# A change to a kernel

A Trainium2 kernel in Tile for eight cores. Each change is traced through the code before it is run; then its result is given, and at the end why.

## The reference

~~~python
import math
import jax, jax.numpy as jnp
from jax import lax
import numpy as np
D_MODEL = 4096
BATCH = 1
SEQ = 256
DEPTH = 1
CHUNK = 64
Q_BLOCK = 128
HEAD_DIM = 128
ATTN_WIDTH = D_MODEL // 2
ATTN_HEADS = ATTN_WIDTH // HEAD_DIM
RNN_WIDTH = D_MODEL // 2
RNN_BLOCKS = 16
RNN_BLOCK_DIM = RNN_WIDTH // RNN_BLOCKS
CONV_W = 4
RG_C = 8.0
N_BRANCH = 2
EPS = 1e-6
IN_SPLITS = (ATTN_WIDTH, ATTN_WIDTH, ATTN_WIDTH, ATTN_WIDTH, ATTN_HEADS, RNN_WIDTH, RNN_WIDTH)
IN_COLS = sum(IN_SPLITS)
kernel_name = "hybrid_fox_rglru_gated_merge"
def _rms(xf, eps=EPS):
    return xf * lax.rsqrt(jnp.mean(jnp.square(xf), axis=-1, keepdims=True) + eps)
def _split_cols(p):
    idx = np.cumsum(IN_SPLITS)[:-1].tolist()
    return jnp.split(p, idx, axis=-1)
def _forgetting_attention(q, k, v, log_f):
    B, H, S, Dh = q.shape
    n_blocks = S // Q_BLOCK
    scale = 1.0 / math.sqrt(Dh)
    F = jnp.cumsum(log_f, axis=-1)
    k_pos = jnp.arange(S)
    def block(i):
        start = i * Q_BLOCK
        q_blk = lax.dynamic_slice_in_dim(q, start, Q_BLOCK, axis=2)
        F_q = lax.dynamic_slice_in_dim(F, start, Q_BLOCK, axis=2)
        s = jnp.einsum('bhqd,bhkd->bhqk', q_blk, k) * scale
        s = s + (F_q[..., :, None] - F[..., None, :])
        q_pos = start + jnp.arange(Q_BLOCK)
        mask = q_pos[:, None] >= k_pos[None, :]
        s = jnp.where(mask, s, jnp.float32(-1e30))
        p = jax.nn.softmax(s, axis=-1)
        return jnp.einsum('bhqk,bhkd->bhqd', p, v)
    out = lax.map(block, jnp.arange(n_blocks))
    out = jnp.transpose(out, (1, 2, 0, 3, 4)).reshape(B, H, S, Dh)
    return out
def _causal_depthwise_conv(x, w, b):
    S = x.shape[1]
    xp = jnp.pad(x, ((0, 0), (CONV_W - 1, 0), (0, 0)))
    out = b
    for tap in range(CONV_W):
        out = out + xp[:, tap:tap + S, :] * w[tap]
    return out
def _rg_lru(xr, w_rg_a, b_rg_a, w_rg_x, b_rg_x, lru_lambda):
    B, S, W = xr.shape
    xb = xr.reshape(B, S, RNN_BLOCKS, RNN_BLOCK_DIM)
    r = jax.nn.sigmoid(jnp.einsum('bsnd,nde->bsne', xb, w_rg_a).reshape(B, S, W) + b_rg_a)
    i = jax.nn.sigmoid(jnp.einsum('bsnd,nde->bsne', xb, w_rg_x).reshape(B, S, W) + b_rg_x)
    log_a = -RG_C * r * jax.nn.softplus(-lru_lambda)
    a = jnp.exp(log_a)
    mult = jnp.sqrt(-jnp.expm1(2.0 * log_a))
    bx = mult * (i * xr)
    def combine(left, right):
        a_l, b_l = left
        a_r, b_r = right
        return a_l * a_r, a_r * b_l + b_r
    _, h = lax.associative_scan(combine, (a, bx), axis=1)
    return h
def setup_float32(seed: int = 0) -> dict:
    key = jax.random.key(0)
    ks = jax.random.split(key, 24)
    D = D_MODEL
    f32 = jnp.float32
    nrm = lambda k, shape, s: jax.random.normal(k, shape, f32) * s
    x = nrm(ks[0], (BATCH, SEQ, D), 1.0)
    c = nrm(ks[1], (BATCH, D), 1.0)
    w_ada = nrm(ks[2], (D, 3 * D), 0.5 * D ** -0.5)
    b_ada = nrm(ks[3], (3 * D,), 0.02)
    norm_w = 1.0 + nrm(ks[4], (D,), 0.02)
    w_in = nrm(ks[5], (D, IN_COLS), D ** -0.5)
    b_f = 3.0 + nrm(ks[6], (ATTN_HEADS,), 0.5)
    q_norm_w = 1.0 + nrm(ks[7], (HEAD_DIM,), 0.02)
    k_norm_w = 1.0 + nrm(ks[8], (HEAD_DIM,), 0.02)
    conv_w = nrm(ks[9], (CONV_W, RNN_WIDTH), CONV_W ** -0.5)
    conv_b = nrm(ks[10], (RNN_WIDTH,), 0.02)
    w_rg_a = nrm(ks[11], (RNN_BLOCKS, RNN_BLOCK_DIM, RNN_BLOCK_DIM), RNN_BLOCK_DIM ** -0.5)
    b_rg_a = nrm(ks[12], (RNN_WIDTH,), 0.02)
    w_rg_x = nrm(ks[13], (RNN_BLOCKS, RNN_BLOCK_DIM, RNN_BLOCK_DIM), RNN_BLOCK_DIM ** -0.5)
    b_rg_x = nrm(ks[14], (RNN_WIDTH,), 0.02)
    a_base = jax.random.uniform(ks[15], (RNN_WIDTH,), f32, 0.9, 0.999)
    sig_l = a_base ** (1.0 / RG_C)
    lru_lambda = jnp.log(sig_l) - jnp.log1p(-sig_l)
    w_br_attn = nrm(ks[16], (ATTN_WIDTH, D), ATTN_WIDTH ** -0.5)
    w_br_rnn = nrm(ks[17], (RNN_WIDTH, D), RNN_WIDTH ** -0.5)
    w_gate = nrm(ks[18], (D, N_BRANCH * D), D ** -0.5)
    b_gate = nrm(ks[19], (N_BRANCH * D,), 0.02)
    w_out = nrm(ks[20], (D, D), D ** -0.5)
    return {"x": x, "c": c, "w_ada": w_ada, "b_ada": b_ada, "norm_w": norm_w,
            "w_in": w_in, "b_f": b_f, "q_norm_w": q_norm_w, "k_norm_w": k_norm_w,
            "conv_w": conv_w, "conv_b": conv_b, "w_rg_a": w_rg_a, "b_rg_a": b_rg_a,
            "w_rg_x": w_rg_x, "b_rg_x": b_rg_x, "lru_lambda": lru_lambda,
            "w_br_attn": w_br_attn, "w_br_rnn": w_br_rnn, "w_gate": w_gate,
            "b_gate": b_gate, "w_out": w_out}
def reference_float32(x, c, w_ada, b_ada, norm_w, w_in, b_f, q_norm_w, k_norm_w, conv_w, conv_b,
              w_rg_a, b_rg_a, w_rg_x, b_rg_x, lru_lambda, w_br_attn, w_br_rnn, w_gate,
              b_gate, w_out):
    dt = x.dtype
    f32 = jnp.float32
    B, S, D = x.shape
    mod = jnp.dot(jax.nn.silu(c.astype(f32)), w_ada.astype(f32)) + b_ada.astype(f32)
    shift, scale, gate_res = jnp.split(mod, 3, axis=-1)
    for _layer in range(DEPTH):
        h = _rms(x.astype(f32)) * norm_w.astype(f32)
        h = (h * (1.0 + scale[:, None, :]) + shift[:, None, :]).astype(dt)
        proj = jnp.einsum('bsd,de->bse', h, w_in)
        q, k, v, z_a, f_logit, x_r, z_r = _split_cols(proj)
        def heads(t):
            return t.reshape(B, S, ATTN_HEADS, HEAD_DIM).transpose(0, 2, 1, 3).astype(f32)
        qh = _rms(heads(q)) * q_norm_w.astype(f32)
        kh = _rms(heads(k)) * k_norm_w.astype(f32)
        vh = heads(v)
        log_f = jax.nn.log_sigmoid(f_logit.astype(f32) + b_f.astype(f32))
        log_f = jnp.transpose(log_f, (0, 2, 1))
        att = _forgetting_attention(qh, kh, vh, log_f)
        att = att.transpose(0, 2, 1, 3).reshape(B, S, ATTN_WIDTH)
        y_a = (att * jax.nn.silu(z_a.astype(f32))).astype(dt)
        y_a = jnp.einsum('bsw,wd->bsd', y_a, w_br_attn)
        xc = _causal_depthwise_conv(x_r.astype(f32), conv_w.astype(f32), conv_b.astype(f32))
        hr = _rg_lru(xc, w_rg_a.astype(f32), b_rg_a.astype(f32), w_rg_x.astype(f32),
                     b_rg_x.astype(f32), lru_lambda.astype(f32))
        y_r = (hr * jax.nn.silu(z_r.astype(f32))).astype(dt)
        y_r = jnp.einsum('bsw,wd->bsd', y_r, w_br_rnn)
        g = jax.nn.sigmoid(jnp.einsum('bsd,de->bse', h, w_gate).astype(f32) + b_gate.astype(f32))
        g_a, g_r = jnp.split(g, N_BRANCH, axis=-1)
        merged = (g_a * y_a.astype(f32) + g_r * y_r.astype(f32)).astype(dt)
        out = jnp.einsum('bsd,de->bse', merged, w_out)
        x = (x.astype(f32) + gate_res[:, None, :] * out.astype(f32)).astype(dt)
    return x
_drawn_inputs = setup_float32
def setup_float32(seed=0):
    import zlib
    import numpy as np
    out = dict(_drawn_inputs(seed))
    spreads = {}
    factors = {'b_ada': 3.884,
     'norm_w': 8.0,
     'b_f': 6.715,
     'q_norm_w': 8.0,
     'k_norm_w': 8.0,
     'conv_b': 6.569,
     'w_rg_a': 2.871,
     'b_rg_a': 64.0,
     'b_rg_x': 41.322,
     'b_gate': 21.846}
    for name, (base, spread) in spreads.items():
        noise = np.random.default_rng([zlib.crc32(name.encode()), seed]).standard_normal(out[name].shape)
        drawn = base * np.exp(spread * noise) if base else spread * noise
        out[name] = __import__('jax').numpy.asarray(drawn.astype(out[name].dtype))
    for name, factor in factors.items():
        out[name] = (out[name] * factor).astype(out[name].dtype)
    return out
def setup_inputs():
    return {k: jnp.asarray(v).astype(jnp.bfloat16) for k, v in setup_float32(0).items()}
def reference(**inputs):
    out = reference_float32(**{k: v.astype(jnp.float32) for k, v in inputs.items()})
    return jax.tree.map(lambda v: v.astype(jnp.bfloat16), out)
~~~

## The kernel

This version passes the check below. Parts that the changes do not touch are left out, as marked.

~~~python
import math
from concourse import bass, mybir
from concourse.libnrt import PhysicalAddress, logical_to_physical_core_id
AF = mybir.ActivationFunctionType
ALU = mybir.AluOpType
AX = mybir.AxisListType
ET = mybir.EngineType
BF = mybir.dt.bfloat16
F32 = mybir.dt.float32
C8 = ("core_a", "core_b", "hbm")
EPS = 1e-6
GROUPS = [list(range(8))]
# ... lines 13 to 17 left out
        "conv_b": (C8,),
        "w_rg_a": (C8, None, None),
        "b_rg_a": (C8,),
        "w_rg_x": (C8, None, None),
        "b_rg_x": (C8,),
        "lru_lambda": (C8,),
        "w_br_attn": (None, C8),
        "w_br_rnn": (None, C8),
        "w_out": (None, C8),
    }
R_BM, R_NW, R_C, N1 = 0, 64, 96, 128
# ... lines 29 to 35 stand in the diff
        logical_to_physical_core_id(base + r, arm.node_id_4 & 1, trn_type="TRN2") for r in range(8)
    ]
def remote_dst(ap, phys, sem):
    pa = PhysicalAddress.from_phys(phys)
    return bass.Dst(ap, rid=pa.rid, pnc=pa.pnc, write_sem=sem.sem)
def all_gather(tc, cc, sem, src, slot):
    for arm in tc.SwitchCoreId([ET.Pool], n=256):
        rank, cores = chip_cores(arm)
        me = arm.pa.phys
        near = [p for p in cores if p % 8 // 4 == me % 8 // 4]
        far = [p for p in cores if p % 8 // 4 != me % 8 // 4]
        cc.remote_dma_fused([
            bass.RemoteDMATransfer(dma_engine_mask=mask, src=src, dsts=[remote_dst(slot(rank), p, sem) for p in ps])
            for mask, ps in ((NEAR_MASK, near), (FAR_MASK, far))
        ])
def gather_to_first(tc, cc, sem, src, slot, acquire):
    for arm in tc.SwitchCoreId([ET.Pool], n=256):
        rank, cores = chip_cores(arm)
        same = cores[0] % 8 // 4 == arm.pa.phys % 8 // 4
        if rank:
            cc.remote_dma_fused([
                bass.RemoteDMATransfer(dma_engine_mask=0xFFFF if same else FAR_MASK, src=src,
                                       dsts=[remote_dst(slot(rank), cores[0], sem)])
            ])
        else:
            cc.wait_entry_barrier(synchronizes=acquire)
            cc.wait_inc(sem, 3 * 16 + 4 * 8, acquire=acquire)
class Stream:
    def __init__(self, tc, pool, nc, items):
        self.tc, self.pool, self.nc, self.items = tc, pool, nc, items
        self.tiles = {}
        self.pos = 0
        self.last = []
    def fill(self, limit=None):
# ... lines 70 to 76 stand in the diff
                d = self.nc.sync.dma_start(out=dst(v), in_=src, allow_slow_non_contiguous=True)
                self.throttle(d)
                names.append(d)
            self.last.append(names[0])
            self.tiles[key] = v
    def throttle(self, d):
        if len(self.last) >= DEPTH:
            self.tc.add_manual_dep(
                d.ins, self.last[-DEPTH].ins.name,
                mybir.DependencyInfo(mybir.DependencyClass.Sync, mybir.DependencyReason.DATA),
                reason="loads in flight")
    def get(self, key):
        return self.tiles[key]
    def done(self, key):
        del self.tiles[key]
        self.fill()
def kernel(tc, ins, outs):
    nc = tc.nc
    ins = {k: v[tuple(slice(None) for _ in v.shape)] for k, v in ins.items()}
    out = outs[0][:, :, :]
    x = ins["x"]
    w_ada, w_in, w_gate = ins["w_ada"], ins["w_in"], ins["w_gate"]
    b_ada, b_gate = ins["b_ada"], ins["b_gate"]
    with (
        tc.sbuf_pool(name="const", bufs=1) as cp,
        tc.sbuf_pool(name="big", bufs=1) as bigp,
        tc.sbuf_pool(name="tmp", bufs=3) as tp,
        tc.sbuf_pool(name="wts", bufs=WBUFS) as wp,
        tc.psum_pool(name="psum", bufs=1) as pp,
    ):
        ctx = tc.manual_schedule(engines=None)
        ctx.__enter__()
        pid = nc.sync.partition_id()
        def bank(i, dtype=F32):
            return pp.tile([128, 512 if dtype == F32 else 1024], dtype, name=f"b{i}", tag=f"b{i}")
        def mm(o, l, r, start, stop):
            nc.tensor.matmul(o, l, r, start=start, stop=stop, skip_group_check=True)
        rows0 = cp.tile([16, 128], BF, name="rows0")
        rows1 = cp.tile([N1, 128], BF, name="rows1")
# ... lines 116 to 142 stand in the diff
        ld(rows1, R_C, 32, c_flat, nc.gpsimd)
        onesf = cp.tile([128, 128], F32, name="onesf")
        nc.vector.memset(onesf[:], 1.0)
        def flat(k, c):
            return lambda t: t[:, 0:k * c].rearrange("p (k c) -> p k c", k=k)
        whole = lambda v: v
        items = []
        ada_rows = w_ada[bass.ds(pid % 2 * 2048, 2048), :]
        def ada(P):
            col = pid // 4 * 4096 + pid // 2 % 2 * 256 + P * 512
            for g in range(2):
                src = ada_rows[g * 1024:(g + 1) * 1024, bass.ds(col, 256)].rearrange("(k p) c -> p k c", p=128)
                items.append((("m", P, g), flat(8, 256), [(whole, src)]))
        def inB(P):
            src = w_in[P * 512:(P + 1) * 512, :].rearrange("(k p) c -> p k c", p=128)
            items.append((("B", P), lambda t: t[:, 0:2048].rearrange("p (k s c) -> p k s c", s=2, k=4), [
                ((lambda v, s=s: v[:, :, s]), src[:, :, bass.ds(pid * 256 + 8208 + s * 2048, 256)])
                for s in range(2)]))
# ... lines 161 to 184 stand in the diff
        for eh in range(2):
            for nm in ("w_br_rnn", "w_br_attn"):
                for g in range(2):
                    src = ins[nm][g * 1024:(g + 1) * 1024, eh * 256:(eh + 1) * 256].rearrange(
                        "(k p) c -> p k c", p=128)
                    items.append(((nm, eh, g), flat(8, 256), [(whole, src)]))
        for e in range(4):
            v = ins["w_out"].rearrange("(r e p) c -> e p r c", r=8, e=4, p=128)
            for g in range(2):
# ... lines 194 to 201 stand in the diff
        lnh = cp.tile([128, 1], F32, name="lnh")
        nc.vector.memset(lnh[:], math.log(0.5))
        xpad = cp.tile([128, 2, 260], F32, name="xpad")
        nc.vector.memset(xpad[:, :, 0:3], 0.0)
        def silu_c(dst, src):
            nc.scalar.activation(dst, src, AF.Exp, scale=-1.0)
            nc.vector.tensor_scalar(dst, dst, 1e30, 1.0, ALU.min, ALU.add)
            nc.vector.reciprocal(dst, dst)
            nc.vector.tensor_mul(dst, dst, src)
        mps = bank(7)
        def modulation(P, *gs):
            for g in gs or range(2):
                w = W.get(("m", P, g))
                for k in range(8):
                    kc = g * 8 + k
                    for e in range(2):
                        mm(mps[:, 2 * P + e:2 * P + e + 1], w[:, k, e * 128:(e + 1) * 128], cs[:, kc:kc + 1],
                           P == 0 and kc == 0 and e == 0, kc == 15)
                W.done(("m", P, g))
            if g == 0:
                return
            mine = cp.tile([128, 2], F32, name=f"mine{P}")
# ... lines 224 to 241 stand in the diff
        nc.vector.tensor_copy(ch[:], t0[:, 0:16])
        csh = cp.tile([128, 16], F32, name="csh")
        silu_c(csh[:], ch[:])
        cs = cp.tile([128, 16], BF, name="cs")
        nc.vector.tensor_copy(cs[:], csh[:])
        ss = cp.tile([128, 2], F32, name="ss")
        for h in range(2):
            sq = tp.tile([128, 512], BF, name="sq", tag="sq")
            if h:
                nc.vector.scalar_tensor_tensor(sq[:], xres[:, h, :], 1.0, xres[:, h, :], ALU.mult, ALU.mult,
                                               accum_out=ss[:, h:h + 1])
            else:
# ... lines 254 to 271 stand in the diff
        nc.scalar.activation(rstd[:], rstd[:], AF.Exp, scale=-0.5)
        rdiag = cp.tile([128, 256], F32, name="rdiag")
        for h in range(2):
            nc.vector.tensor_scalar(rdiag[:, h * 128:(h + 1) * 128], ident[:], rstd[:, h:h + 1], None, ALU.mult)
        rps_b = bank(4)
        mm(rps_b[:, 0:256], onesf[:], rdiag[:], True, True)
        warm_up(5)
        rstd_b = cp.tile([128, 256], F32, name="rstd_b")
        hT = bigp.tile([128, 32, 256], BF, name="hT", tag="S2")
        def modulate(P):
            rb = rstd_b[:] if P else rps_b[:, 0:256]
            es = cp.tile([128, 4, 2], F32, name=f"es{P}")
            nc.vector.tensor_add(es[:], ev[P][:, :, 0, :], ev[P][:, :, 1, :])
            ef = es[:].rearrange("p (t u) e -> p t (u e)", t=2)
            nc.vector.tensor_add(ef, ef, vec1[:, R_BM:R_BM + 64].rearrange("p (t k) -> p t k", t=2)[
                :, :, 4 * P:4 * P + 4])
            sh = es[:, 0:2, :].rearrange("p u e -> p (u e)")
            am = cp.tile([128, 4], F32, name=f"am{P}")
            nc.vector.scalar_tensor_tensor(am[:], es[:, 2:4, :].rearrange("p u e -> p (u e)"), 1.0,
                                           vec1[:, R_NW + 4 * P:R_NW + 4 * P + 4], ALU.add, ALU.mult)
# ... lines 292 to 298 stand in the diff
        mask = cp.tile([128, 128], BF, name="mask")
        nc.gpsimd.memset(mask[:], 0.0)
        nc.gpsimd.affine_select(out=mask[:], in_=mask[:], pattern=[[-1, 128]], compare_op=ALU.is_ge,
                                fill=-1e30, base=0, channel_multiplier=1)
        tri = cp.tile([128, 256], BF, name="tri")
        nc.gpsimd.memset(tri[:], 1.0)
        nc.gpsimd.affine_select(out=tri[:], in_=tri[:], pattern=[[1, 256]], compare_op=ALU.is_ge,
                                fill=0.0, base=0, channel_multiplier=-1)
        onesb = cp.tile([128, 128], BF, name="onesb")
        nc.vector.memset(onesb[:], 1.0)
        pid_g = nc.gpsimd.partition_id()
        bf_row = cp.tile([1, 2], BF, name="bf_row")
        bgr_row = cp.tile([1, 512], BF, name="bgr_row")
        wrg = cp.tile([128, 4, 128], BF, name="wrg")
        csf = cp.tile([128, 32], F32, name="csf")
        def small_loads():
            g = nc.gpsimd
            ld(rows2, R_GA, 4, b_gate[bass.ds(pid_g * 512, 512)], g)
            ld(rows2, R_GB, 4, b_gate[bass.ds(pid_g * 512 + 4096, 512)], g)
# ... lines 318 to 322 left out
            ld(rows2, R_LM, 2, ins["lru_lambda"], g)
            ld(rows2, R_QN, 1, ins["q_norm_w"], g)
            ld(rows2, R_KN, 1, ins["k_norm_w"], g)
            yield
            g.dma_start(out=bf_row[:], in_=ins["b_f"][None, :])
            g.dma_start(out=bgr_row[:], in_=b_ada[bass.ds(pid_g * 512 + 8192, 512)][None, :])
            yield
            g.dma_start(out=wrg[:, 0:2, :], in_=ins["w_rg_a"].rearrange("n d e -> d n e"))
            g.dma_start(out=wrg[:, 2:4, :], in_=ins["w_rg_x"].rearrange("n d e -> d n e"))
            yield
# ... lines 333 to 339 stand in the diff
                for k in range(4):
                    kc = 4 * P + k
                    for e in range(2):
                        mm(acc[nm][:, e * 256:(e + 1) * 256], w[:, k, s, e * 128:(e + 1) * 128], hT[:, kc, :],
                           kc == 0 and e == 0, kc == 31)
            W.done(("B", P))
        def proj_A(P, *hfs):
            for hf in hfs or range(2):
                w = W.get(("A", P, hf))
                for k in range(2):
                    kc = 4 * P + hf * 2 + k
                    for s, nm in ((1, "k"), (0, "q"), (3, "za")):
                        for e in range(2):
# ... lines 353 to 359 stand in the diff
        sp4 = cp.tile([128, 2], F32, name="sp4")
# ... lines 361 to 373 stand in the diff
            if P == 5:
                mm(mps[:, 64:64 + N2], rows2[:], ident[0:N2, 0:N2], False, True)
                nc.vector.tensor_copy(vec[:], mps[:, 64:64 + N2])
                nc.vector.tensor_scalar(hv[:], vec[:], 0.5, None, ALU.mult)
                lam = vec[:, R_LM:R_LM + 2]
                nc.scalar.activation(spt[:], lam, AF.Abs)
                nc.scalar.activation(spt[:], spt[:], AF.Exp, scale=-1.0)
                nc.scalar.activation(spt[:], spt[:], AF.Ln, bias=1.0)
                nc.vector.tensor_scalar(sp4[:], lam, -1.0, 0.0, ALU.mult, ALU.max)
                nc.vector.tensor_add(sp4[:], sp4[:], spt[:])
                nc.vector.tensor_scalar(sp4[:], sp4[:], 4.0, None, ALU.mult)
                nc.vector.tensor_scalar(nsp4[:], sp4[:], -1.0, None, ALU.mult)
                nc.vector.tensor_scalar(qw[:], vec[:, R_QN:R_QN + 1], 1.0 / math.sqrt(128.0), None, ALU.mult)
            proj_B(P)
            if P == 7:
# ... lines 389 to 395 stand in the diff
        def silu2(i, nm):
            nc.scalar.activation(sz[:, i, :], acc[nm][:], AF.Tanh, scale=0.5)
            nc.vector.scalar_tensor_tensor(sz[:, i, :], sz[:, i, :], 1.0, acc[nm][:], ALU.add, ALU.mult)
        nc.scalar.copy(xpad[:, :, 3:259], acc["xr"][:].rearrange("p (n s) -> p n s", n=2))
        nc.scalar.preload_act_table_set("exp_and_others")
        for n in range(2):
            nc.vector.tensor_scalar(xc[:, n, :], xpad[:, n, 3:259], vec[:, R_CW + 6 + n:R_CW + 7 + n],
                                    vec[:, R_CB + n:R_CB + n + 1], ALU.mult, ALU.add)
        for t in (2, 1, 0):
            for n in range(2):
                nc.vector.scalar_tensor_tensor(xc[:, n, :], xpad[:, n, t:t + 256],
                                               vec[:, R_CW + 2 * t + n:R_CW + 2 * t + n + 1], xc[:, n, :],
                                               ALU.mult, ALU.add)
        nc.vector.tensor_copy(xcb[:], xc[:])
# ... lines 410 to 457 stand in the diff
                nc.scalar.activation(tr[:, gi, n, :], rps[gi][:, n * 256:(n + 1) * 256], AF.Tanh, scale=0.5,
                                     bias=hv[:, rb + n:rb + n + 1])
        av = cp.tile([128, 2, 256], F32, name="av")
        tl = cp.tile([128, 2, 256], F32, name="tl")
        for n in range(2):
            nc.scalar.activation(tl[:, n, :], tr[:, 0, n, :], AF.Tanh, scale=sp4[:, n:n + 1], bias=sp4[:, n:n + 1])
        nc.scalar.preload_act_table_set("natural_log_exp_and_others")
        rq = cp.tile([128, 2, 512], F32, name="rq")
        for i in range(2):
            nc.scalar.activation(rq[:, i, :], ssq[i][:], AF.Ln, scale=1.0 / 128, bias=epst[:])
        for i in range(2):
            nc.scalar.activation(rq[:, i, :], rq[:, i, :], AF.Exp, scale=-0.5)
        nc.scalar.activation(az[:], az[:], AF.Exp, scale=-1.0)
        nc.scalar.activation(az[:], az[:], AF.Ln, bias=1.0)
        for n in range(2):
            nc.scalar.activation(av[:, n, :], tr[:, 0, n, :], AF.Exp, scale=nsp4[:, n:n + 1], bias=nsp4[:, n:n + 1])
        qn = cp.tile([128, 512], F32, name="qn")
        kn = cp.tile([128, 512], F32, name="kn")
        nc.vector.scalar_tensor_tensor(qn[:], acc["q"][:], qw[:], rq[:, 0, :], ALU.mult, ALU.mult)
        nc.vector.scalar_tensor_tensor(kn[:], acc["k"][:], vec[:, R_KN:R_KN + 1], rq[:, 1, :], ALU.mult, ALU.mult)
        nc.vector.tensor_add(nlf[:], nlf[:], az[:])
        nlh = cp.tile([128, 4], BF, name="nlh")
# ... lines 480 to 483 left out
        nlfb = cp.tile([128, 2, 4, 128], BF, name="nlfb")
        for t in range(2):
            for i in range(4):
                nc.vector.tensor_scalar(nlfb[:, t, i, :], onesb[:], nll[:, t, i:i + 1], None, ALU.mult)
        m2 = cp.tile([128, 2, 256], F32, name="m2")
        nc.vector.tensor_mul(m2[:], av[:], av[:])
        nc.vector.scalar_tensor_tensor(m2[:], m2[:], 1.0, tl[:], ALU.add, ALU.mult)
        nc.vector.tensor_scalar(m2[:], m2[:], 1e-19, None, ALU.max)
        m2f = m2[:].rearrange("p n s -> p (n s)")
        nc.scalar.activation(m2f, m2f, AF.Ln)
# ... lines 494 to 501 stand in the diff
            s = sc[hh]
            mm(s[:, 0:128], q_[:, 0:128], k_[:, 0:128], True, False)
            mm(s[:, 0:128], ident[:], mask[:], False, False)
            mm(s[:, 256:512], q_[:, 128:256], k_, False, False)
            mm(s[:, 384:512], ident[:], mask[:], False, False)
            for t in range(2):
                mm(s[:, 0:128], nlfb[:, t, hh, :], tri[:, 0:128], False, t == 1)
                mm(s[:, 256:512], nlfb[:, t, hh, :], tri[:], False, False)
                mm(s[:, 384:512], nlfb[:, t, 2 + hh, :], tri[:, 0:128], False, t == 1)
        nm = cp.tile([128, 4], F32, name="nm")
        rsum = cp.tile([128, 4], F32, name="rsum")
        pr = cp.tile([128, 2, 384], BF, name="pr")
        blocks = []
        for hh in range(2):
            for qb in range(2):
                i = hh * 2 + qb
                src = sc[hh][:, 256 * qb:256 * qb + 128 * (qb + 1)]
                dst = pr[:, hh, 128 * qb:128 * qb + 128 * (qb + 1)]
                blocks.append((i, dst))
                nc.vector.tensor_reduce(nm[:, i:i + 1], src, AX.X, ALU.max, negate=True)
                nc.scalar.activation(dst, src, AF.Exp, bias=nm[:, i:i + 1], accum_out=rsum[:, i:i + 1])
# ... lines 523 to 530 stand in the diff
        ya_t = cp.tile([128, 2, 256], BF, name="ya_t")
        for n in range(2):
            nc.vector.tensor_tensor_scan(hs[:, n, :], av[:, n, :], bx[:, n, :], 0.0, ALU.mult, ALU.add)
        nc.vector.scalar_tensor_tensor(yr_t[:], hs[:], 0.5, sz[:, 0, :].rearrange("p (n s) -> p n s", n=2),
                                       ALU.mult, ALU.mult)
        yg = bigp.tile([128, 2, 8, 2, 256], BF, name="yg", tag="S0")
        c2 = tc.collective(replica_groups=GROUPS, shared_outs=[yg[:]], sems=2)
        cc2 = c2.__enter__()
        ptp = bank(2, BF)
        for hh in range(2):
            for b in range(3):
                nc.tensor.transpose(ptp[:, (hh * 3 + b) * 128:(hh * 3 + b + 1) * 128],
                                    pr[:, hh, b * 128:(b + 1) * 128], ident[:])
        pT = cp.tile([128, 2, 384], BF, name="pT")
# ... lines 545 to 554 stand in the diff
            mm(o[:, 0:128], v0, pT[:, hh, 0:128], hh == 0, True)
            mm(o[:, 128:256], v0, pT[:, hh, 128:256], False, False)
            mm(o[:, 128:256], v1, pT[:, hh, 256:384], False, True)
        nc.vector.scalar_tensor_tensor(ya_t[:].rearrange("p n s -> p (n s)"), att[:], 0.5, sz[:, 1, :],
                                       ALU.mult, ALU.mult)
# ... lines 560 to 567 stand in the diff
            w = W.get(("gr", g))
            for k in range(4):
                kc = g * 4 + k
                if kc == 0:
                    nc.vector.tensor_scalar(gacc[:], w[:, k, :], csf[:, 0:1], None, ALU.mult)
                else:
                    nc.vector.scalar_tensor_tensor(gacc[:], w[:, k, :], csf[:, kc:kc + 1], gacc[:],
                                                   ALU.mult, ALU.add)
            W.done(("gr", g))
        for g in range(5):
            res_gate(g)
        ones_row = onesb[0:1, :]
        gb = cp.tile([128, 512], F32, name="gb")
        mgg = bigp.tile([128, 4, 8, 256], BF, name="mgg", tag="S1")
        c3 = tc.collective(replica_groups=GROUPS, shared_outs=[mgg[:]], sems=4)
        cc3 = c3.__enter__()
        for e in range(4):
            bps = bank((1, 3, 0, 7)[e])
            ec = slice(e % 2 * 128, e % 2 * 128 + 128)
            for b, nm_ in enumerate(("w_br_rnn", "w_br_attn")):
                for g in range(2):
                    w = W.get((nm_, e // 2, g))
                    for k in range(8):
                        kc = g * 8 + k
                        mm(bps[:, b * 256:(b + 1) * 256], w[:, k, ec], yg[:, b, kc // 2, kc % 2, :],
                           b == 0 and kc == 0, kc == 15)
                    if e % 2:
                        W.done((nm_, e // 2, g))
            m1 = tp.tile([128, 2, 256], F32, name="m1", tag="sq")
            mg = cp.tile([128, 256], BF, name=f"mg{e}")
            nc.vector.scalar_tensor_tensor(m1[:, 0, :], th[1][:, e, :], 1.0, bps[:, 0:256], ALU.add, ALU.mult)
            nc.vector.scalar_tensor_tensor(m1[:, 1, :], th[0][:, e, :], 1.0, bps[:, 256:512], ALU.add, ALU.mult)
            nc.vector.tensor_add(mg[:], m1[:, 0, :], m1[:, 1, :])
            all_gather(tc, cc3, cc3.sems[e], mg[:], lambda r: mgg[:, e, r])
            if e:
                cc3.wait_inc(cc3.sems[e - 1], 64, acquire=[mgg[:, e - 1]])
            if e < 3:
                res_gate(5 + e)
        cc3.wait_inc(cc3.sems[3], 64, acquire=[mgg[:, 3]])
        c3.__exit__(None, None, None)
        gbp = bank(2)
        mm(gbp[:], onesf[:], gacc[:], True, False)
        mm(gbp[:], ones_row, bgr_row[:], False, True)
        nc.scalar.activation(gb[:], gbp[:], AF.Copy, scale=0.5)
        og = bigp.tile([128, 8192], BF, name="og", tag="S2")
        c4 = tc.collective(replica_groups=GROUPS, shared_outs=[og[:]], sems=3)
        cc4 = c4.__enter__()
        ops = [(0, 0, 512, bank(4)), (1, 0, 256, bank(5)), (1, 256, 256, bank(6))]
        stores = []
        def finish(i):
# ... lines 618 to 621 left out
            dst = og[:, lo:lo + 8 * cn].rearrange("p (r c) -> p r c", r=8)
            nc.vector.tensor_mul(o1[:, 0:cn], ps[:, 0:cn], gb[:, sl])
            nc.vector.tensor_add(dst[:, 0], o1[:, 0:cn], xres[:, h, sl])
            gather_to_first(tc, cc4, cc4.sems[i], dst[:, 0], lambda r: dst[:, r], [dst])
            stores.append((out[0, h * 128:(h + 1) * 128, :].rearrange("p (r c) -> p r c", r=8)[:, :, sl], dst))
        def out_proj(i, *es):
            h, c0, cn, ps = ops[i]
            for e in es:
                for g in range(2):
                    w = W.get(("wo", e, g))
                    for k in range(4):
                        mm(ps[:, 0:cn], mgg[:, e, g * 4 + k, h * 128:(h + 1) * 128],
# ... lines 634 to 637 left out
        for other in tc.Switch({ET.SP: (pid + 7) // 8}, n=2):
# ... lines 639 to 643 left out
~~~

## The check

Each version is built for the chip and then run in the instruction-level simulator with its race detector on. The run must end, and the outputs must be finite and agree with the reference within bounds. A version can fail by a data race, a semaphore race, a deadlock, NaN or inf, wrong values, a read of memory that it has not written, or a refusal by the build. The simulator fills memory that was never written with NaN and refuses most reads of bytes that still belong to an earlier tile. Tile gives a tile its slot at its first write; tiles of one tag take their slots in the order in which the code first writes them, while other ready work may be reordered; a deadlock over slots is found when the kernel is built.

## Change 1, to the kernel above

~~~diff
--- before.py
+++ after.py
@@ -29,7 +29,6 @@
 R_GA, R_GB, R_CW, R_CB, R_BA, R_BX, R_LM, R_QN, R_KN, N2 = 0, 4, 8, 16, 18, 20, 22, 24, 25, 26
 WBUFS = 21
 DEPTH = 3
-ND = 3
 def chip_cores(arm):
     base = arm.logical - arm.logical % 8
     return arm.logical % 8, [
@@ -70,7 +69,12 @@
         while self.pos < len(self.items) and len(self.tiles) < WBUFS and (limit is None or self.pos < limit):
             key, shape, parts = self.items[self.pos]
             self.pos += 1
-            t = self.pool.tile([128, 2064], BF, name="w", tag="w")
+            if key is None:
+                d = self.nc.sync.dma_start(out=shape, in_=parts)
+                self.throttle(d)
+                self.last.append(d)
+                continue
+            t = self.pool.tile([128, 2048], BF, name="w", tag="w")
             v = shape(t)
             names = []
             for i, (dst, src) in enumerate(parts):
@@ -116,27 +120,29 @@
         rows2 = cp.tile([N2, 128], BF, name="rows2")
         def ld(t, r, n, src, eng):
             eng.dma_start(out=t[r:r + n, :], in_=src.rearrange("(a b) -> a b", b=128))
-        x_sb = bigp.tile([128, 2 * ND + 1, 1024], BF, name="x_sb", tag="S0")
-        xr = x_sb[:, 0:ND].rearrange("p n (h c) -> p n h c", h=2)
-        xTd = x_sb[:, ND:2 * ND].rearrange("p n (k s) -> p n k s", k=4)
-        xTo = x_sb[:, 2 * ND].rearrange("p (k s) -> p k s", k=4)
+        xr = bigp.tile([128, 8, 2, 512], BF, name="xr", tag="S0")
+        xT = bigp.tile([128, 8, 4, 256], BF, name="xT", tag="S1")
         xres = cp.tile([128, 2, 512], BF, name="xres")
-        def load_x(dst, col, eng):
-            return eng.dma_start(out=dst, in_=x[0, :, bass.ds(col, 512)].rearrange("(h p) c -> p h c", p=128))
+        def x_cols(col):
+            return x[0, :, bass.ds(col, 512)].rearrange("(h p) c -> p h c", p=128)
         for q in range(2):
-            load_x(xr[:, q], q * 512, nc.scalar)
+            nc.scalar.dma_start(out=xr[:, q], in_=x_cols(q * 512))
         nc.scalar.preload_act_table_set("natural_log_exp_and_others")
         c_flat = ins["c"].rearrange("a b -> (a b)")
         ld(rows0, 0, 16, c_flat[bass.ds(pid % 2 * 2048, 2048)], nc.sync)
-        xdma = load_x(xres[:], pid * 512, nc.sync)
+        xdma = nc.sync.dma_start(out=xres[:], in_=x_cols(pid * 512))
+        frow = cp.tile([128, 4, 16], BF, name="frow")
+        nc.sync.dma_start(out=frow[:], in_=w_in[bass.ds(pid * 512, 512), 8192:8208].rearrange(
+            "(k p) c -> p k c", p=128), allow_slow_non_contiguous=True)
+        pid_v = nc.vector.partition_id()
         ident = cp.tile([128, 128], BF, name="ident")
         nc.gpsimd.memset(ident[:], 1.0)
         nc.gpsimd.affine_select(out=ident[:], in_=ident[:], pattern=[[-1, 128]], compare_op=ALU.is_equal,
                                 fill=0.0, base=0, channel_multiplier=1)
         ev = [cp.tile([128, 4, 2, 2], F32, name=f"ev{P}") for P in range(8)]
-        xT = bigp.tile([128, 8, 4, 256], BF, name="xT", tag="S1")
+        fall = cp.tile([128, 8, 4, 16], BF, name="fall")
         sg = cp.tile([128, 8, 2], F32, name="sg")
-        c1 = tc.collective(replica_groups=GROUPS, shared_outs=[e[:] for e in ev] + [xT[:], sg[:]], sems=10)
+        c1 = tc.collective(replica_groups=GROUPS, shared_outs=[e[:] for e in ev] + [fall[:], sg[:]], sems=10)
         cc1 = c1.__enter__()
         ld(rows1, R_BM, 64, b_ada[0:8192], nc.gpsimd)
         ld(rows1, R_NW, 32, ins["norm_w"], nc.gpsimd)
@@ -161,24 +167,33 @@
         def inA(P, hf):
             r0 = P * 512 + hf * 256
             src = w_in[r0:r0 + 256, :].rearrange("(k p) c -> p k c", p=128)
-            items.append((("A", P, hf), lambda t: t[:, 0:2064].rearrange("p (k s c) -> p k s c", k=2, s=4), [
-                ((lambda v, k=k: v[:, k, :, 0:256]), src[:, k, 0:8192].rearrange("p (s c) -> p s c", s=4)[
-                    :, :, bass.ds(pid * 256, 256)]) for k in range(2)] + [
-                (lambda v: v[:, :, 2, 256:258], src[:, :, bass.ds(pid * 2 + 8192, 2)])]))
+            items.append((("A", P, hf), lambda t: t[:, 0:2048].rearrange("p (k s c) -> p k s c", k=2, s=4), [
+                ((lambda v, k=k: v[:, k]), src[:, k, 0:8192].rearrange("p (s c) -> p s c", s=4)[
+                    :, :, bass.ds(pid * 256, 256)]) for k in range(2)]))
+        def in_x(q):
+            if q < 8:
+                items.append((None, xr[:, q], x_cols(q * 512)))
+        def gate0(e, j):
+            src = w_gate[j * 1024:(j + 1) * 1024, bass.ds(pid * 512 + e * 256, 256)].rearrange("(k p) c -> p k c", p=128)
+            items.append((("g0", e, j), flat(8, 256), [(whole, src)]))
         ada(0)
         for P in range(8):
             inB(P)
             inA(P, 0)
             if P == 0:
                 ada(1)
+            in_x(2 * P + 2)
             inA(P, 1)
+            in_x(2 * P + 3)
             if P + 2 < 8:
                 ada(P + 2)
-        for half in range(2):
-            for g in range(8):
-                src = w_gate[g * 512:(g + 1) * 512, bass.ds(pid * 512 + half * 4096, 512)].rearrange(
-                    "(k p) c -> p k c", p=128)
-                items.append((("g", half, g), flat(4, 512), [(whole, src)]))
+            if P >= 4:
+                gate0(0, P - 4)
+        for j in range(4):
+            gate0(1, j)
+        for g in range(8):
+            src = w_gate[g * 512:(g + 1) * 512, bass.ds(pid * 512 + 4096, 512)].rearrange("(k p) c -> p k c", p=128)
+            items.append((("g1", g), flat(4, 512), [(whole, src)]))
         for g in range(8):
             src = w_ada[g * 512:(g + 1) * 512, bass.ds(pid * 512 + 8192, 512)].rearrange("(k p) c -> p k c", p=128)
             items.append((("gr", g), flat(4, 512), [(whole, src)]))
@@ -194,8 +209,6 @@
                 items.append((("wo", e, g), flat(4, 512), [(whole, v[e][:, g * 4:g * 4 + 4, :])]))
         W = Stream(tc, wp, nc, items)
         W.last += [xdma]
-        W.fill(2)
-        W.last += [load_x(xr[:, q], q * 512, nc.sync) for q in range(2, ND)]
         W.fill()
         epst = cp.tile([128, 1], F32, name="epst")
         nc.vector.memset(epst[:], EPS)
@@ -224,18 +237,18 @@
             nc.vector.tensor_copy(mine[:], mps[:, 2 * P:2 * P + 2])
             all_gather(tc, cc1, cc1.sems[P], mine[:], lambda r: ev[P][:, r // 2, r % 2, :])
             cc1.wait_inc(cc1.sems[P], 64, acquire=[ev[P][:]])
-        def transpose_x(src, dst, b, copy):
+        def transpose_x(q, b, copy):
             t = bank(b, BF)
             for i in range(4):
                 for h in range(2):
                     nc.tensor.transpose(t[:, i * 256 + h * 128:i * 256 + h * 128 + 128],
-                                        src[:, h, i * 128:(i + 1) * 128], ident[:])
-            copy(dst.rearrange("p k s -> p (k s)"), t[:])
+                                        xr[:, q, h, i * 128:(i + 1) * 128], ident[:])
+            copy(xT[:, q].rearrange("p k s -> p (k s)"), t[:])
         def warm_up(n):
             t = bank(0)
             for _ in range(n):
                 mm(t[:], ident[:], xr[:, 0, 0, :], True, True)
-        transpose_x(xr[:, 0], xTd[:, 0], 1, nc.vector.tensor_copy)
+        transpose_x(0, 1, nc.vector.tensor_copy)
         t0 = bank(4, BF)
         nc.tensor.transpose(t0[:, 0:16], rows0[:], ident[0:16, 0:16])
         ch = cp.tile([128, 16], F32, name="ch")
@@ -254,18 +267,16 @@
                 nc.scalar.activation(sq[:], xres[:, h, :], AF.Square, accum_out=ss[:, h:h + 1])
         all_gather(tc, cc1, cc1.sems[8], ss[:], lambda r: sg[:, r, :])
         cc1.wait_inc(cc1.sems[8], 64, acquire=[sg[:]])
-        transpose_x(xres, xTo, 2, nc.scalar.copy)
-        transpose_x(xr[:, 1], xTd[:, 1], 3, nc.vector.tensor_copy)
+        all_gather(tc, cc1, cc1.sems[9], frow[:], lambda r: fall[:, r])
+        transpose_x(1, 3, nc.vector.tensor_copy)
         warm_up(3)
         modulation(0, 0)
         modulation(0, 1)
-        all_gather(tc, cc1, cc1.sems[9], xTo, lambda r: xT[:, r])
+        cc1.wait_inc(cc1.sems[9], 64, acquire=[fall[:]])
         vec1 = cp.tile([128, N1], F32, name="vec1")
         mm(mps[:, 128:128 + N1], rows1[:], ident[:], False, True)
         nc.vector.tensor_copy(vec1[:], mps[:, 128:128 + N1])
         warm_up(4)
-        for q in range(2, ND):
-            transpose_x(xr[:, q], xTd[:, q], 5, nc.scalar.copy)
         rstd = cp.tile([128, 2], F32, name="rstd")
         nc.vector.tensor_reduce(rstd[:], sg[:].rearrange("p r h -> p h r"), AX.X, ALU.add)
         nc.scalar.activation(rstd[:], rstd[:], AF.Ln, scale=1.0 / 4096, bias=epst[:])
@@ -292,7 +303,7 @@
             for k in range(4):
                 kc = 4 * P + k
                 ht = tp.tile([128, 256], F32, name="ht", tag="ht")
-                nc.vector.scalar_tensor_tensor(ht[:], (xTd if P < ND else xT)[:, P, k, :], am[:, k:k + 1], rb, ALU.mult, ALU.mult)
+                nc.vector.scalar_tensor_tensor(ht[:], xT[:, P, k, :], am[:, k:k + 1], rb, ALU.mult, ALU.mult)
                 nc.scalar.activation(hT[:, kc, :], ht[:], AF.Identity, bias=sh[:, k:k + 1])
         modulate(0)
         nc.vector.tensor_copy(rstd_b[:], rps_b[:, 0:256])
@@ -333,7 +344,9 @@
             yield
         small = small_loads()
         acc = {"xr": bank(0), "zr": bank(1), "za": bank(2), "q": bank(5), "k": bank(6)}
-        vps = [bank(3), bank(4)]
+        vps = bank(3)
+        fw = cp.tile([128, 32, 2], BF, name="fw")
+        nc.vector.tensor_copy(fw[:], fall[:].rearrange("p r k c -> p (r k) c")[:, :, bass.ds(pid_v * 2, 2)])
         def proj_B(P):
             w = W.get(("B", P))
             for s, nm in enumerate(("xr", "zr")):
@@ -353,7 +366,9 @@
                             mm(acc[nm][:, e * 256:(e + 1) * 256], w[:, k, s, e * 128:(e + 1) * 128], hT[:, kc, :],
                                kc == 0 and e == 0, kc == 31)
                     for h in range(2):
-                        mm(vps[h][:, 0:258], hT[:, kc, h * 128:(h + 1) * 128], w[:, k, 2, :], kc == 0, kc == 31)
+                        ht = hT[:, kc, h * 128:(h + 1) * 128]
+                        mm(vps[:, h * 256:(h + 1) * 256], ht, w[:, k, 2, :], kc == 0 and h == 0, kc == 31)
+                        mm(mps[:, 32 + 2 * h:34 + 2 * h], ht, fw[:, kc, :], False, False)
                 W.done(("A", P, hf))
         vec = cp.tile([128, N2], F32, name="vec")
         hv = cp.tile([128, N2], F32, name="hv")
@@ -361,13 +376,42 @@
         spt = cp.tile([128, 2], F32, name="spt")
         nsp4 = cp.tile([128, 2], F32, name="nsp4")
         qw = cp.tile([128, 1], F32, name="qw")
+        th = [cp.tile([128, 4, 256], F32, name=f"th{h}") for h in range(2)]
+        gps = {}
+        pieces = iter([("g0", 0, j) for j in range(4)] + [("g0", 1, j) for j in range(4)] + [
+            ("g1", g) for g in range(8)])
+        def gate_piece():
+            key = next(pieces)
+            w = W.get(key)
+            if key[0] == "g0":
+                _, eh, j = key
+                if j == 0:
+                    gps[0, eh] = bank(4 if eh == 0 else 0)
+                for k in range(8):
+                    kc = j * 8 + k
+                    for e in range(2):
+                        mm(gps[0, eh][:, e * 256:(e + 1) * 256], w[:, k, e * 128:(e + 1) * 128], hT[:, kc, :],
+                           kc == 0 and e == 0, kc == 31)
+            else:
+                g = key[1]
+                if g == 0:
+                    gps[1, 0], gps[1, 1] = bank(5), bank(6)
+                for k in range(4):
+                    kc = g * 4 + k
+                    for e in range(4):
+                        mm(gps[1, e // 2][:, (e % 2) * 256:(e % 2) * 256 + 256], w[:, k, e * 128:(e + 1) * 128],
+                           hT[:, kc, :], kc == 0 and e % 2 == 0, kc == 31)
+            W.done(key)
+        def gate_tanh(half):
+            for e in range(4):
+                rb = (R_GA, R_GB)[half] + e
+                nc.scalar.activation(th[half][:, e, :], gps[half, e // 2][:, (e % 2) * 256:(e % 2) * 256 + 256],
+                                     AF.Tanh, scale=0.5, bias=hv[:, rb:rb + 1])
         for P in range(8):
             if P:
                 modulate(P)
             if 1 <= P < 7:
                 modulation(P + 1)
-                if P == ND - 1:
-                    cc1.wait_inc(cc1.sems[9], 64, acquire=[xT[:]])
                 next(small)
             if P == 1:
                 silu_c(csf[:], vec1[:, R_C:R_C + 32])
@@ -389,7 +433,15 @@
                 break
             if P == 0:
                 modulation(1)
-            proj_A(P)
+            if P < 3:
+                transpose_x(2 * P + 2, 4, nc.scalar.copy)
+                proj_A(P, 0)
+                transpose_x(2 * P + 3, 4, nc.scalar.copy)
+                proj_A(P, 1)
+            else:
+                proj_A(P)
+            if P >= 4:
+                gate_piece()
         sz = cp.tile([128, 2, 512], F32, name="sz")
         xc = cp.tile([128, 2, 256], F32, name="xc")
         xcb = cp.tile([128, 2, 256], BF, name="xcb")
@@ -410,48 +462,31 @@
         silu2(0, "zr")
         proj_A(7)
         for h in range(2):
-            mm(vps[h][:, 256:258], onesb[0:1, :], bf_row[:], False, True)
+            mm(mps[:, 32 + 2 * h:34 + 2 * h], onesb[0:1, :], bf_row[:], False, True)
         c1.__exit__(None, None, None)
-        th = [cp.tile([128, 4, 256], F32, name=f"th{h}") for h in range(2)]
-        gps = {}
-        def gate_piece(half, g):
-            if g == 0:
-                gps[half] = [bank(0), bank(7)] if half == 0 else [bank(5), bank(6)]
-            w = W.get(("g", half, g))
-            for k in range(4):
-                kc = g * 4 + k
-                for e in range(4):
-                    mm(gps[half][e // 2][:, (e % 2) * 256:(e % 2) * 256 + 256], w[:, k, e * 128:(e + 1) * 128],
-                       hT[:, kc, :], kc == 0 and e % 2 == 0, kc == 31)
-            W.done(("g", half, g))
-        def gate_tanh(half):
-            for e in range(4):
-                rb = (R_GA, R_GB)[half] + e
-                nc.scalar.activation(th[half][:, e, :], gps[half][e // 2][:, (e % 2) * 256:(e % 2) * 256 + 256],
-                                     AF.Tanh, scale=0.5, bias=hv[:, rb:rb + 1])
         sqk = cp.tile([128, 2, 512], BF, name="sqk")
         nc.scalar.activation(sqk[:, 1, :], acc["k"][:], AF.Square)
         nc.scalar.activation(sqk[:, 0, :], acc["q"][:], AF.Square)
         zf = cp.tile([128, 2, 2], F32, name="zf")
         zff = zf[:].rearrange("p a b -> p (a b)")
         v_sb = cp.tile([128, 2, 256], BF, name="v_sb")
-        for h in range(2):
-            nc.vector.tensor_copy(zf[:, h, :], vps[h][:, 256:258])
-            nc.vector.tensor_copy(v_sb[:, h, :], vps[h][:, 0:256])
+        nc.vector.tensor_copy(zff, mps[:, 32:36])
+        nc.vector.tensor_copy(v_sb[:].rearrange("p h c -> p (h c)"), vps[:])
         az = cp.tile([128, 4], F32, name="az")
         nlf = cp.tile([128, 4], F32, name="nlf")
         nc.vector.tensor_scalar(nlf[:], zff, -1.0, 0.0, ALU.mult, ALU.max)
         nc.vector.scalar_tensor_tensor(az[:], nlf[:], 2.0, zff, ALU.mult, ALU.add)
         silu2(1, "za")
-        gate_piece(0, 0)
+        gate_piece()
+        gate_piece()
         rps = [bank(1), bank(2)]
         for gi in range(2):
             for n in range(2):
                 mm(rps[gi][:, n * 256:(n + 1) * 256], wrg[:, gi * 2 + n, :], xcb[:, n, :], n == 0, True)
-        ssq = [bank(3), bank(4)]
+        ssq = [bank(3), bank(7)]
         for i in range(2):
             mm(ssq[i][:], onesb[:], sqk[:, i, :], True, True)
-        gate_piece(0, 1)
+        gate_piece()
         tr = cp.tile([128, 2, 2, 256], F32, name="tr")
         for gi, rb in ((0, R_BA), (1, R_BX)):
             for n in range(2):
@@ -494,8 +529,8 @@
         nc.scalar.activation(m2f, m2f, AF.Exp, scale=0.5, bias=lnh[:])
         bx = tr[:, 1, :, :]
         nc.vector.scalar_tensor_tensor(bx, bx, 1.0, xc[:], ALU.add, ALU.mult)
-        gate_piece(0, 2)
-        gate_piece(0, 3)
+        gate_piece()
+        gate_piece()
         sc = [bank(1), bank(3)]
         for hh in range(2):
             q_, k_ = qn[:, hh * 256:(hh + 1) * 256], kn[:, hh * 256:(hh + 1) * 256]
@@ -523,8 +558,8 @@
         for i, dst in blocks:
             nc.vector.reciprocal(rsum[:, i:i + 1], rsum[:, i:i + 1])
             nc.vector.tensor_scalar(dst, dst, rsum[:, i:i + 1], None, ALU.mult)
-        gate_piece(0, 4)
-        gate_piece(0, 5)
+        gate_piece()
+        gate_piece()
         nc.vector.tensor_mul(bx, bx, m2[:])
         hs = tl
         yr_t = cp.tile([128, 2, 256], BF, name="yr_t")
@@ -545,10 +580,9 @@
         nc.vector.tensor_copy(pT[:].rearrange("p a b -> p (a b)"), ptp[:, 0:768])
         all_gather(tc, cc2, cc2.sems[0], yr_t[:], lambda r: yg[:, 0, r])
         cc2.wait_inc(cc2.sems[0], 64, acquire=[yg[:, 0]])
-        gate_piece(0, 6)
-        gate_piece(0, 7)
+        gate_piece()
         gate_tanh(0)
-        att = bank(4)
+        att = bank(7)
         for hh in range(2):
             o = att[:, hh * 256:(hh + 1) * 256]
             v0, v1 = v_sb[:, 0, hh * 128:(hh + 1) * 128], v_sb[:, 1, hh * 128:(hh + 1) * 128]
@@ -560,8 +594,8 @@
         all_gather(tc, cc2, cc2.sems[1], ya_t[:], lambda r: yg[:, 1, r])
         cc2.wait_inc(cc2.sems[1], 64, acquire=[yg[:, 1]])
         c2.__exit__(None, None, None)
-        for g in range(8):
-            gate_piece(1, g)
+        for _ in range(4):
+            gate_piece()
         gate_tanh(1)
         gacc = cp.tile([128, 512], F32, name="gacc")
         def res_gate(g):
~~~

### Trace

1. The diff in order.
 - Hunk 1 removes `ND`.
 - Hunk 2: `fill` takes items with `key is None` (a plain load on `nc.sync`); `w` shrinks from 2064 to 2048 columns.
 - Hunk 3: `xr` [128,8,2,512] on tag S0, `xT` [128,8,4,256] on S1 at the start; new `frow`, `fall`, `pid_v`; `fall` replaces `xT` in the shared outs of `c1`.
 - Hunk 4: items. `inA` loses its f columns, `in_x` and `gate0` are new, the gate's second half becomes `("g1", g)`.
 - Hunks 5 to 8: the `ND` loads go, `transpose_x` takes q, semaphore 9 carries `frow`, `modulate` reads `xT`.
 - Hunks 9 and 10: `vps` is one bank 3; `fw` is new; f logits go to `mps` columns 32 to 35.
 - Hunks 11 and 12: `th`, `gps`, `pieces`, `gate_piece` move before the main loop; transposes through bank 4 and gate pieces enter the loop.
 - The rest: `ssq` and `att` use bank 7, and the calls of `gate_piece` change.

2. Space. S0 was 7·1024·2 = 14336 bytes for `x_sb`, but `yg` already makes that tag 16384; `xr` is 8·2·512·2 = 16384. S1 and S2 stay at 16384. The new const tiles are 128 + 1024 + 128 = 1280 bytes, and `w` gives back 21·32 = 672. Growth is about 0.6 KiB, which likely fits.

3. Are the x columns loaded before their transposes? q = 0, 1 come from `nc.scalar.dma_start`. `in_x(2 * P + 2)` and `in_x(2 * P + 3)` give q = 2,3 at P=0, 4,5 at P=1, 6,7 at P=2, and `if q < 8` stops the rest. The first `W.fill()` holds 9 tiles after P=0, 14 after P=1, 19 after P=2, so all six loads are issued before any loop transpose. Tile orders the reads behind those writes.

4. Is each `xT[:, P]` written before `modulate(P)`? q=0 and q=1 are transposed before the loop. Trip P=0 makes 2 and 3, trip 1 makes 4 and 5, trip 2 makes 6 and 7; `modulate(2)` runs at trip 2 and `modulate(7)` at trip 7. Every read follows its writer.

5. Bank 4: `t0`, then `rps_b`, whose last reader is `nc.vector.tensor_copy(rstd_b[:], rps_b[:, 0:256])` before the loop, then six transposes in trips 0 to 2, then `gps[0, 0]` from trip 4. The successions agree with code order.

6. The gathered f weights. `frow` holds rows pid·512 + k·128 + p, and `fall[:, r]` receives them, so `(r k)` is kc = 4r + k, as `fw[:, kc, :]` wants; columns `pid_v * 2` match the old `pid * 2 + 8192`. Semaphore 9 still has one gather and one wait, `cc1.wait_inc(cc1.sems[9], 64, acquire=[fall[:]])`, before `fw` is copied. All cores send 9 before they wait for semaphores 0 and 9, so no cycle of waits appears.

7. Could the f logits in bank 7 be cleared? The only start there is `P == 0 and kc == 0 and e == 0` in `modulation(0, 0)`, before the first `proj_A`. The Trainium skill's PSUM page states that a start clears the bits of the whole bank and that a later matmul without it overwrites where the bit is clear, then adds. Columns 32:34 and 34:36 are disjoint from 0 to 15, 64 to 89 and 128 to 255. The first f matmul overwrites and the other 31 add, followed by the bias. `zff` is copied before `ssq[1]` takes bank 7.

8. `vps`: start at `kc == 0 and h == 0` only; h=1 finds clear bits and overwrites columns 256 to 511. The `v_sb` copy precedes `ssq[0]` in bank 3. Sound.

9. Are the gate pieces complete? `pieces` yields 4 + 4 + 8 = 16 keys, one per call. In the loop, `if P >= 4: gate_piece()` stands after the `break` taken at P=7, so trips 4, 5 and 6 give three calls: ("g0",0,0), (0,1), (0,2). `proj_A(7)` after the loop has no `gate_piece` beside it.

10. The calls after the loop: two after `silu2(1, "za")`, giving ("g0",0,3) and ("g0",1,0); one after `ssq`, ("g0",1,1); two before `sc`, ("g0",1,2) and ("g0",1,3); two after the softmax, ("g1",0) and ("g1",1); one before `gate_tanh(0)`, ("g1",2); `for _ in range(4)` gives ("g1",3) to ("g1",6). That is 12, and 3 + 12 = 15. Key 16, ("g1",7), is never taken.

11. Could a left-out line hold the sixteenth call? The old code shows all eight `gate_piece(0, 0)` to `gate_piece(0, 7)` plus its loop of eight, and the left-out lines are untouched, so a hidden call there would have been a ninth for its half and would have ended in a missing key. None is hidden.

12. The effect. For half 1, kc = g·4 + k reaches only 27; kc = 28 to 31, rows 3584 to 4095 of `w_gate`, are never added. `gate_tanh(1)` then reads banks 5 and 6, which pieces 0 to 6 wrote in full width, so the data are finite and written. `th[1]` is the gate on `bps[:, 0:256]`, the `w_br_rnn` branch. One eighth of the contraction is absent. With `norm_w` scaled by 8, h has a spread near 8, so the missing part has a spread near 8·√(1/8), about 2.8, in the sigmoid's argument. That moves many gates far, and the merged sum carries it into `w_out`.

13. Does the unread tile hang the stream? `("g1", 7)` stays in `W.tiles`, so `len(self.tiles) < WBUFS` leaves 20 for the others. Items are consumed in nearly item order, so `fill` still reaches `wo`. Its tile has only DMA writers; nothing waits for a reader. The missing `kc == 31` leaves the stop flag unset, as the passing `sc` columns 256 to 383 also do, and the PSUM page gives that flag no observable effect. No deadlock follows.

14. Some further bank successions: bank 0 goes to `gps[0, 1]` after the `xpad` copy read `acc["xr"]`; banks 5 and 6 go to g1 after `qn` and `kn`; `att` in bank 7 follows the reads of `ssq`; `bps` in bank 0 follows `gate_tanh(0)`. These close.

15. Weighing. No race, space or hang fault was found. The fifteen calls for sixteen pieces are certain on every schedule and leave finite but incomplete sums in the recurrent branch's gate. The forecast is a completed run whose output differs from the reference well beyond rounding.

Verdict before the run: it gives wrong values (chance of passing: 3 in 100).

### Result

The version gave wrong values.

~~~text
AssertionError: relative error 2.049815e-01 > 2e-2
assert 0.20498154294719434 < 0.02
~~~

## Trying a fix

Step 10 found it: fifteen `gate_piece()` calls for sixteen keys leave `("g1", 7)` unread, so 512 of 4096 rows are missing from `th[1]`. That is a large error against the bound, as the message's 0.20498 against 0.02 shows. One further call before `gate_tanh(1)` supplies them.

~~~diff
--- before.py
+++ after.py
@@ -595,5 +595,5 @@
         cc2.wait_inc(cc2.sems[1], 64, acquire=[yg[:, 1]])
         c2.__exit__(None, None, None)
-        for _ in range(4):
+        for _ in range(5):
             gate_piece()
         gate_tanh(1)
~~~

The calls become 3 + 8 + 5 = 16, so `next(pieces)` is never exhausted and `("g1", 7)` adds kc 28 to 31 in banks 5 and 6 before `gate_tanh(1)` reads them. `W.done` also returns its slot, so no space or slot order is strained. The risk left is a smaller numeric fault hidden behind the first, in the f columns or the `xT` layout; the indexing of both holds in the printed code. Chance of passing: 94 in 100.

The patched version passed the check.

The patched version passed, which confirms the missing sixteenth call as the fault. The patch cures it: all eight `g1` pieces are now summed in banks 5 and 6 before `gate_tanh(1)`. It adds no wait and gives up no part of the change, and the printed code shows no second place to mend. The pass holds for the simulator; the patched version was not run on a chip.

## Why change 1 failed

The rule comes from the code: every K piece of a contraction must be accumulated before the sum is read. Before the change the explicit indices protected these lines, since `gate_piece(0, 0)` to `gate_piece(0, 7)` and a loop over `range(8)` named each piece. An iterator does not complain about a key left over. The omission is in the program itself, so a chip would compute the same incomplete gate (not run).

The trace in hindsight. The forecast was right. Steps 9 and 10 decided it, and both recount. Step 12 carried the missing piece to kc = 28 to 31 and the recurrent gate. Step 11 argued about left-out lines from the visible old calls and not from a guess; the patched version, which adds exactly one call, agrees with it. The run reached the comparison of values, so step 13's question about a hang is settled for this run. The patched version's pass supports, in the simulator, the f logits in `mps`, the single `vps` bank and the bank successions of steps 5, 7, 8 and 14.

To carry over. When explicitly indexed accumulation pieces are replaced by calls on a shared iterator, count its keys against every call site, loop trips up to a `break` included, and check that the last key of each sum is drawn before that sum is read.
